# A change to a kernel

A Trainium2 kernel in raw Bass. Each change is traced through the code before it is run; then its result is given, and at the end why.

## The inputs

From the reference program:

~~~python
D_MODEL = 1024
BATCH = 1
SEQ = 256
DEPTH = 2
PLE_DIM = 256
ROPE_THETA = 500000.0
NORM_EPS = 1e-6
Q_BLOCK = 128
DA_HEADS = 4
DA_DQK = 64
DA_DV = 2 * DA_DQK
DA_ROT = DA_DQK // 4
SSD_HEADS = 8
SSD_HEADDIM = 64
SSD_DINNER = SSD_HEADS * SSD_HEADDIM
SSD_GROUPS = 2
SSD_DSTATE = 128
SSD_CONV = 4
SSD_CHUNK = 128
SSD_CONV_DIM = SSD_DINNER + 2 * SSD_GROUPS * SSD_DSTATE
GLA_HEADS = 4
GLA_DK = 64
GLA_DV = 128
GLA_GATE_RANK = 16
GLA_GATE_NORMALIZER = 16.0
GLA_CHUNK = 64
DA_WIDTH = DA_HEADS * DA_DV
GLA_WIDTH = GLA_HEADS * GLA_DV
MIX_WIDTH = DA_WIDTH + SSD_DINNER + GLA_WIDTH
D_FF = -(-8 * D_MODEL // (3 * 256)) * 256
IN_SIZES = (
    DA_HEADS * 2 * DA_DQK,
    DA_HEADS * 2 * DA_DQK,
    DA_WIDTH,
    SSD_DINNER,
    SSD_CONV_DIM,
    SSD_HEADS,
    GLA_HEADS * GLA_DK,
    GLA_HEADS * GLA_DK,
    GLA_WIDTH,
    GLA_WIDTH,
    GLA_GATE_RANK,
)
IN_COLS = sum(IN_SIZES)
IN_SPLITS = tuple(int(v) for v in np.cumsum(IN_SIZES)[:-1])
DEPTH_2 = 1
def setup_inputs(seed=0):
    out = dict(first_inputs(seed))
    for name, value in second_inputs(seed + 1).items():
        if name != "x":
            out[name + "_2"] = value
    return out
def setup_inputs(seed=0):
    import zlib
    import numpy as np
    out = dict(_drawn_inputs(seed))
    spreads = {}
    factors = {'da_q_norm': 3.383,
     'da_k_norm': 4.221,
     'da_lambda_q1': 2.843,
     'da_sub_norm': 3.709,
     'ssd_norm': 2.718,
     'gla_b_gate': 5.251,
     'gla_norm': 3.696,
     'norm1_g_2': 3.499,
     'hg_lower_bounds_2': 3.283,
     'hg_norm_g_2': 5.91,
     'conv_b_2': 3.985,
     'lru_b_r_2': 8.0,
     'lru_b_i_2': 7.051,
     'norm2_g_2': 3.295,
     'b_group_2': 4.441,
     'b_router_2': 5.323,
     'final_g_2': 2.818}
    for name, (base, spread) in spreads.items():
        noise = np.random.default_rng([zlib.crc32(name.encode()), seed]).standard_normal(out[name].shape)
        drawn = base * np.exp(spread * noise) if base else spread * noise
        out[name] = __import__('jax').numpy.asarray(drawn.astype(out[name].dtype))
    for name, factor in factors.items():
        out[name] = (out[name] * factor).astype(out[name].dtype)
    return out
~~~

## The kernel

This version passes the check below. Parts that the changes do not touch are left out, as marked.

~~~python
import math
from contextlib import ExitStack
import concourse.bass as bass
from concourse import mybir
import numpy as np
F32 = mybir.dt.float32
I32 = mybir.dt.int32
ACT = mybir.ActivationFunctionType
ALU = mybir.AluOpType
AX = mybir.AxisListType
P = 128
D = 1024
KD = D // P
SEQ = 256
# ... lines 15 to 17 left out
SLOT = 4096
NB = 3
NPS = 8
DA_H, DQK, DV, ROT = 4, 64, 128, 16
ROPE_THETA = 500000.0
SSD_H, SSD_P, SSD_N, SSD_G, CONV = 8, 64, 128, 2, 4
# ... lines 24 to 27 left out
KM = MIX // P
COL = dict(q=0, k=512, v=1024, z=1536, xbc=2048, dt=3072, gq=3080, gk=3336, gv=3592, gg=4104, lr=4616)
NM = 16
NTOK = NM + SEQ
# ... lines 32 to 39 left out
NXS = 8
# ... lines 41 to 50 left out
UNITS = 12
def unit_tiles(first, last):
    return [(("unit", u), 1) for u in range(first, last + 1)]
SECOND_TILES = (
    [("m1", 4), ("hf", 4), ("hq", 2)]
    + [tile for i in range(4) for tile in ((("lx", i), 2), (("lev", i), 2))]
# ... lines 57 to 63 stand in the diff
    first, n = {}, 0
    for name, count in [("cp", 2)]:
        first[name] = n
# ... lines 67 to 75 left out
        first[name] = n
        n += count
    return first, n
TILE, N_TILES = number_tiles()
TURN_TILE, ROUTE_TILE, RANK_TILE = (TILE["m2"], TILE["m2b"]), (TILE["rt"], TILE["rtb"]), (TILE["rk"], TILE["rkb"])
ROWS1 = 58
CP1 = dict(an=0, fn=8, cw=16, cb=48, gb=56)
CP2 = dict(n1=0, lb=8, cw=16, cb=48, br=56, bi=64, lam=72)
BC1 = dict(gq=(0, 64), gk=(64, 64), lq1=(128, 64), lk1=(192, 64), lq2=(256, 64), lk2=(320, 64),
           gsub=(384, 128), dtb=(512, 8), alog=(520, 8), dsk=(528, 8), ssdn=(536, 512), glan=(1048, 128))
NBC1 = 1176
BC2 = dict(hgn=(0, 512), fin=(512, 1024), bg=(1536, 4), brt=(1540, 32))
NBC2 = 1572
# ... lines 89 to 94 stand in the diff
def first_loads(d, layer):
    w = d["w_in"][layer].rearrange("(k p) n -> p k n", p=P)
    T = lambda name: TILE[name, layer]
    out = []
    def cols(c0, n, tile):
        out.append(([(0, KD, n, w[:, :, c0:c0 + n])], ("full", tile)))
    cols(COL["q"], 512, T("q") + 1)
# ... lines 102 to 125 left out
        out.append(([(0, n, D, v[:, k:k + n, :])], ("full", last_tile) if last_tile is not None and k + n == k_chunks else ("used",)))
def second_loads(d):
    w = d["w_in_2"][0].rearrange("(k p) n -> p k n", p=P)
    out = []
    def cols(c0, tile):
        out.append(([(0, KD, 512, w[:, :, c0:c0 + 512])], ("full", tile)))
    cols(512, TILE["hf"] + 3)
    cols(0, TILE["hq"] + 1)
    cols(2048, TILE["lx", 1] + 1)
    cols(2560, TILE["lx", 3] + 1)
    cols(1024, TILE["hi", 2])
    cols(1536, TILE["hog", 1])
    for i in range(2):
# ... lines 139 to 150 stand in the diff
    LOADS = first_loads(d, 0) + first_loads(d, 1) + second_loads(d)
    n, freed = 0, []
    for _, by in LOADS:
        if by[0] == "used":
            n += 1
            freed.append(("used", n))
        else:
            freed.append(by)
    N_LOADS = len(LOADS)
    assert len(first_loads(d, 0)) == LAYER_CHUNKS
    full_at, filled = [], [0] * NB
# ... lines 162 to 164 left out
    with ExitStack() as ctx:
        def sb(name, shape, dt=F32):
            return ctx.enter_context(nc.sbuf_tensor(name, shape, dt))
        sems = {}
        def sem(name):
            if name not in sems:
                sems[name] = ctx.enter_context(nc.semaphore(name))
            return sems[name]
        ring = sb("weights", [P, NB, SLOT])
        h = sb("h", [P, NT, D])
        hmeta = sb("h_meta", [P, D])
        xT = sb("xT", [P, KM, NTOK])
        xn = sb("xn", [P, NT, D])
# ... lines 178 to 211 left out
        psum = [ctx.enter_context(nc.psum_tensor(f"bank{i}", [P, 512], F32)) for i in range(NPS)]
# ... lines 213 to 250 left out
        mflat = mix[:, :, :].rearrange("p a b -> p (a b)")
# ... lines 252 to 272 left out
        lx = c.take(KD, NTOK + CONV - 1)
        ly = c.take(KD, SEQ)
        ga = c.take(KD, SEQ)
        gb = c.take(KD, SEQ)
        og = c.take(NT, 512)
# ... lines 278 to 290 left out
        xc = c.take(KD, NTOK)
        ra = c.take(KD, NTOK)
        iu = c.take(KD, NTOK)
        th = c.take(KD, NTOK)
        def heads(v):
            return v.rearrange("p (a b) -> p a b", a=HG_H)
        spare = arena[:, 22400 - SLOT:22400]
        wlev = [heads(mflat[:, 0:1024]), heads(spare[:, 0:1024])]
        qlev = [heads(mflat[:, 1024:2048]), heads(spare[:, 1024:2048])]
        klev = [heads(mflat[:, 2048:3072]), heads(spare[:, 2048:3072])]
        ket = heads(spare[:, 3072:3584])
        kem = heads(spare[:, 3584:4096])
        gel = spare[:, 0:2048].rearrange("p (a b) -> p a b", a=KD)
# ... lines 304 to 309 stand in the diff
        yE = c.take(D)
        pickw = c.take(NT, 2 * SL)
        pickT = c.take(NT * P)
        rank = c.take(NT, NE)
        pick = c.take(NT, P)
        assert c.at <= 22400 - SLOT
        hidE = mflat[:, 128:640]
# ... lines 317 to 325 left out
        first, second = s8[:, 8:10, :], s8[:, 10:12, :]
# ... lines 327 to 339 left out
        def slot(ch, k, n, off=0):
            return ring[:, ch % NB, off:off + k * n].rearrange("p (k n) -> p k n", k=k)
# ... lines 342 to 344 left out
            def next(self, name, by=1):
                self.seen[name] = self.seen.get(name, 0) + by
                return self.seen[name]
        def psum_full(tile):
            return sem(f"psum_full{tile % NPS}")
        def psum_free(tile):
            return sem(f"psum_free{tile % NPS}")
        def fills(tile):
            return tile // NPS + 1
        def chunk_full(ch):
            return sem(f"chunk_full{ch % NB}")
        def gate_up_blocks(ch):
            v = ring[:, ch % NB, :].rearrange("p (q k n) -> p q k n", q=2, k=KD)
            return lambda i, l: v[:, :, 4 * l:4 * l + 4, P * i:P * i + P]
# ... lines 359 to 364 stand in the diff
        def x_blocks(first):
            v = xT[:, first:first + 4, NM:NTOK].rearrange("p (a l) n -> p a l n", l=2)
            return lambda i, l: v[:, :, l, P * i:P * i + P]
# ... lines 368 to 385 left out
        def _(sp):
            sp.dma_start(h[:, :, :], d["x"][0].rearrange("(t p) n -> p t n", p=P)).then_inc(sem("x_loaded"), 16)
            for ch, (parts, _) in enumerate(LOADS):
                if ch >= NB:
                    kind, at = freed[ch - NB]
                    if kind == "used":
                        sp.wait_ge(sem("chunks_used"), at)
                    else:
                        sp.wait_ge(psum_full(at), fills(at))
                for off, k, nn, src, *part in parts:
                    dst = slot(ch, k, nn, off)
                    if part:
                        dst = dst[:, :, part[0][0]:part[0][1]]
                    sp.dma_start(dst, src).then_inc(sem(f"chunk_full{ch % NB}"), 16)
# ... lines 400 to 403 left out
            def expert_load(at, c6, pair):
# ... lines 405 to 408 left out
                sp.dma_start(expert_slot[at], v).then_inc(sem(f"expert_chunk{at}"), 16)
            def chunk_used(n, c6):
                if c6 < 2:
                    sp.wait_ge(sem("gate_full"), n + 1)
                elif c6 < 4:
                    sp.wait_ge(sem("up_full"), n + 1)
                else:
                    sp.wait_ge(sem("y_full"), n * 2 + 2)
            def ring_free(q):
                kind, at = freed[N_LOADS - NB + q]
                if kind == "used":
# ... lines 420 to 426 stand in the diff
            sp.wait_ge(sem("merged_ready"), 4)
            for i in range(2, 6):
                expert_load(i, i, 0)
# ... lines 430 to 437 left out
            for k in range(KE):
                for e in range(2):
                    i = 6 * PAIRS - 2 + e
                    sp.dma_start(expert_slot[i % NXS][:, D * k:D * k + D], wsrc[4 + e][NE - 2 + e][:, D * k:D * k + D]).then_inc(sem(f"last_down{k}"), 16)
            sp.wait_ge(sem("passes_ready"), 1)
# ... lines 443 to 451 left out
            for t in range(NT):
                sp.wait_ge(sem("xn_ready"), NT * (2 * DEPTH + 1) + t + 1)
                sp.dma_start(out[0, P * t:P * t + P, :], xn[:, t, :]).then_inc(sem("out_stored"), 16)
            sp.wait_ge(sem("out_stored"), 16 * NT)
# ... lines 456 to 531 left out
        def _(pe):
            n = Counts()
            mm = nc.tensor.matmul
            def claim(tile):
                if tile >= NPS:
                    pe.wait_ge(psum_free(tile - NPS), fills(tile - NPS))
                return psum[tile % NPS]
# ... lines 539 to 596 left out
                        ins.then_inc(sem("chunks_used"), 1)
                return ch + (k_chunks + 3) // 4
            def seven(tile, name, a, a_sum, w, w_sum, first, last):
                lhs, rhs = dict(p1=(a(0, 0), w(0, 0)), p2=(a(0, 1), w(1, 0)), p3=(a_sum(3), w(1, 1)), p4=(a(1, 1), w_sum(3)),
                                p5=(a_sum(0), w_sum(0)), p6=(a_sum(1), w_sum(1)), p7=(a_sum(2), w_sum(2)))[name]
# ... lines 602 to 613 left out
            for layer in range(DEPTH):
# ... lines 615 to 670 left out
                for i in range(3):
                    tile = T("xbT") + i
                    b = claim(tile)
                    for j in range(4 if i < 2 else 2):
                        src = cx[:, j, P * i:P * i + P] if i < 2 else cx[:, 4 + j, 0:P]
# ... lines 676 to 799 left out
                out(0, "p6", "p5", "p3").then_inc(sem("chunks_used"), 1)
# ... lines 801 to 804 left out
                out(0, "p4").then_inc(sem("sums_used"), 1)
                out(1, "p5", "p3").then_inc(sem("chunks_used"), 1)
# ... lines 807 to 813 left out
                out(1, "p7").then_inc(sem("chunks_used"), 1)
# ... lines 815 to 829 left out
                def gate_up(c, name):
                    w = gate_up_blocks(ch + c)
                    ws = lambda s_: wsum[:, c % 2, s_, :].rearrange("p (q k n) -> p q k n", q=2, k=4)
                    x = lambda l, j: xT[:, 4 * l:4 * l + 4, NM + P * j:NM + P * j + P]
                    lhs, rhs, place_ = dict(
                        p1=(w(0, 0), x(0, 0), 0), p2=(w(0, 1), x(1, 0), 1), p3=(ws(3), x(1, 1), 2), p5=(ws(0), xsum[:, 0], 3),
                        p6=(ws(1), xsum[:, 1], 4), p7=(ws(2), xsum[:, 2], 5), p4=(w(1, 1), xsum[:, 3], 6))[name]
# ... lines 837 to 894 left out
                            ins.then_inc(sem("chunks_used"), 1)
# ... lines 896 to 904 left out
                        ins.then_inc(sem("chunks_used"), 1)
# ... lines 906 to 925 left out
                        ins.then_inc(sem("chunks_used"), 1)
                gate(0, "p7").then_inc(sem("chunks_used"), 1)
# ... lines 928 to 954 left out
                    tile = TILE["lx", i] + j
# ... lines 956 to 1021 left out
            def unit_out(u):
                uc = unit_chunk[u]
                pe.wait_ge(chunk_full(uc), full_at[uc])
# ... lines 1025 to 1029 left out
                ins.then_inc(psum_full(TILE["unit", u]), 1)
# ... lines 1031 to 1047 left out
            r = ch + 2
            pe.wait_ge(chunk_full(r), full_at[r])
            for i, name in enumerate(("lr_r", "lr_i")):
                w = slot(r, LB, P, 1024 * i)
# ... lines 1052 to 1060 stand in the diff
            for m in range(KD):
                b = claim(TILE["ua"] + m // 2)
                o = 256 * (m % 2)
                for k in range(4):
                    ins = mm(b[:, o:o + 256], slot(ch, 4, D)[:, k, P * m:P * m + P], oaT[:, k, :], start=(k == 0), stop=(k == 3))
                if m % 2:
                    ins.then_inc(psum_full(TILE["ua"] + m // 2), 1)
            ch += 1
# ... lines 1069 to 1085 stand in the diff
                for half in range(2):
                    tile = TILE["wo2"] + 2 * t + half
                    b = claim(tile) if k == 0 else psum[tile % NPS]
                    ins = mm(b[:, :], mTt[:, k, P * t:P * t + P], w[:, k % 4, 512 * half:512 * half + 512], start=(k == 0), stop=(k == KD - 1))
# ... lines 1090 to 1104 left out
            def gather_first(t, q):
                pe.wait_ge(sem("first_pick_ready"), t + 1)
                for c4 in range(4):
                    ins = mm(moe_bank[2 + q][:, P * c4:P * c4 + P], xn[:, t, 512 * q + P * c4:512 * q + P * c4 + P], pick[:, t, :],
                             start=(t == 0 and c4 == 0), stop=(t == NT - 1), skip_group_check=True)
                if t == NT - 1:
                    ins.then_inc(sem("xs_full"), 1)
# ... lines 1112 to 1120 stand in the diff
                if k == 0:
                    rows_turned(0)
                if k == 2:
                    route_rows(0)
                if k == 3:
                    ins.then_inc(sem("chunks_used"), 1)
# ... lines 1127 to 1167 left out
            def landed(n, c6):
                if isinstance(n, int):
                    at, times = (6 * n + c6) % NXS, (6 * n + c6) // NXS + 1
                    if n < PAIRS - 1 or c6 < 4:
                        pe.wait_ge(sem(f"expert_chunk{at}"), 16 * times)
                else:
                    at = c6
# ... lines 1175 to 1258 left out
        def _(act):
# ... lines 1260 to 1279 left out
            for layer in range(DEPTH):
# ... lines 1281 to 1383 left out
                for t, half in ((0, 0), (0, 1), (1, 1), (1, 0)):
                    act.wait_ge(sem("gate_in"), n.next("gate_in"))
                    dst = sg[:, t, 512 * half:512 * half + 512]
# ... lines 1387 to 1392 left out
            for m in range(4):
                b = psum[(TILE["hf"] + m) % NPS]
                act.wait_ge(psum_full(TILE["hf"] + m), fills(TILE["hf"] + m))
                act.activation(fT[:, m, :], b[:, 0:NTOK], ACT.Sigmoid).then_inc(sem("f_sig"), 1)
                act.activation(kT[:, m, :], b[:, 0:NTOK], ACT.Sigmoid, scale=-1.0).then_inc(psum_free(TILE["hf"] + m), 1)
# ... lines 1398 to 1406 left out
                    tile = TILE["lx", i] + j
                    copy(lx[:, 2 * i + j, CONV - 1:], tile, psum[tile % NPS][:, 0:NTOK])
            def copy_unit(u):
                dst, func = ((ly, ACT.Copy), (ga, ACT.Sigmoid), (gb, ACT.Sigmoid))[u // 4]
                copy_pair(dst[:, 2 * (u % 4):2 * (u % 4) + 2, :], TILE["unit", u], func)
# ... lines 1412 to 1439 left out
            for name, dst, o in (("lr_r", ra, CP2["br"]), ("lr_i", iu, CP2["bi"])):
                for m in range(LB):
                    copy(dst[:, m, :], TILE[name] + m, psum[(TILE[name] + m) % NPS][:, 0:NTOK], ACT.Sigmoid, bias=cp2[:, o + m:o + m + 1])
# ... lines 1443 to 1445 left out
            act.activation(th, ra, ACT.Tanh, scale=-1.0).then_inc(sem("act_step"), 1)
            act.wait_ge(sem("act_step"), n.next("act_step"))
            act.activation(ra, ra, ACT.Exp).then_inc(sem("a_ready"), 1)
# ... lines 1449 to 1456 stand in the diff
                    copy(xT[:, 4 * half:4 * half + 4, NM + P * t:NM + P * t + P], tile,
                         psum[tile % NPS][:, :].rearrange("p (j t) -> p j t", j=4))
            act.wait_ge(sem("route_exp_asked"), 1)
# ... lines 1460 to 1480 left out
        def _(v):
            n = Counts()
            TT, TS, STT = nc.vector.tensor_tensor, nc.vector.tensor_scalar, nc.vector.scalar_tensor_tensor
            def bank(tile):
                return psum[tile % NPS]
            def rsqrt(cols, width):
                TS(st1[:, 0:cols], st1[:, 0:cols], 1.0 / width, EPS, ALU.mult, ALU.add).then_inc(sem("power_asked"), 1)
                v.wait_ge(sem("power_done"), n.next("power_done"))
            def sum_squares(t):
                nc.vector.tensor_tensor_reduce(out=xn[:, t, :], in0=h[:, t, :], in1=h[:, t, :], scale=1.0, scalar=0.0,
                                               op0=ALU.mult, op1=ALU.add, accum_out=st1[:, t:t + 1]).then_inc(sem("dve_step"), 1)
                v.wait_ge(sem("dve_step"), n.next("dve_step"))
                TS(st1[:, t:t + 1], st1[:, t:t + 1], 1.0 / D, EPS, ALU.mult, ALU.add).then_inc(sem("power_asked"), 1)
            def scaled(t):
                v.wait_ge(sem("power_done"), n.next("power_done"))
                TS(xn[:, t, :], h[:, t, :], st2[:, t:t + 1], None, ALU.mult).then_inc(sem("xn_ready"), 1)
# ... lines 1497 to 1508 left out
            def add_part(tile, t, half):
                k = tile + 2 * t + half
                dst = h[:, t, 512 * half:512 * half + 512]
# ... lines 1512 to 1514 left out
            def step():
                v.wait_ge(sem("dve_step"), n.next("dve_step"))
# ... lines 1517 to 1526 left out
                    k = self.tile("p1")
# ... lines 1528 to 1532 left out
                    TT(dst, a, b, ALU.add).then_inc(sem("dve_step"), 1)
# ... lines 1534 to 1552 left out
                TT(w_sum(0), w(0, 1), w(0, 0), ALU.subtract).then_inc(sem("dve_step"), 1)
                TT(a_sum(0), a(1, 0), a(1, 1), ALU.add).then_inc(sem("dve_step"), 1)
                v.wait_ge(sem("dve_step"), n.next("dve_step", 2))
                TT(w_sum(1), w(1, 1), w_sum(0), ALU.subtract).then_inc(sem("dve_step"), 1)
                TT(a_sum(1), a_sum(0), a(0, 0), ALU.subtract).then_inc(sem("dve_step"), 1)
                v.wait_ge(sem("dve_step"), n.next("dve_step", 2))
# ... lines 1559 to 1565 left out
                TT(s_, s_, ppv[:, t, 512 * half:512 * half + 512], ALU.mult).then_inc(sem("dve_step"), 1)
                step()
                TT(h_part(t, half), h_part(t, half), s_, ALU.add).then_inc(sem("dve_step"), 1)
# ... lines 1569 to 1574 left out
                                               op0=ALU.mult, op1=ALU.add, accum_out=part).then_inc(sem("dve_step"), 1)
                step()
                if begin:
                    TS(total, part, 1.0 / D, EPS, ALU.mult, ALU.add).then_inc(sem("dve_step"), 1)
# ... lines 1579 to 1615 left out
            for layer in range(DEPTH):
# ... lines 1617 to 1635 left out
                    nc.vector.tensor_copy(posf[:, :], pos[:, :]).then_inc(sem("dve_step"), 1)
                    v.wait_ge(sem("dve_step"), n.next("dve_step"))
                    TT(ang[:, :, :], posf[:, :].unsqueeze(2).to_broadcast([P, NT, 8]), frq[:, :].unsqueeze(1).to_broadcast([P, NT, 8]), ALU.mult).then_inc(sem("dve_step"), 1)
                    v.wait_ge(sem("dve_step"), n.next("dve_step"))
                    TS(angk[:, :, :], ang[:, :, :], 1.0 / (2 * math.pi), None, ALU.mult).then_inc(sem("dve_step"), 1)
                    v.wait_ge(sem("dve_step"), n.next("dve_step"))
                    TS(angk[:, :, :], angk[:, :, :], 12582912.0, None, ALU.add).then_inc(sem("dve_step"), 1)
                    v.wait_ge(sem("dve_step"), n.next("dve_step"))
                    TS(angk[:, :, :], angk[:, :, :], 12582912.0, None, ALU.subtract).then_inc(sem("dve_step"), 1)
                    v.wait_ge(sem("dve_step"), n.next("dve_step"))
                    for part in (6.28125, 0.0019350051879882812, 3.0199158e-07):
                        STT(ang[:, :, :], angk[:, :, :], -part, ang[:, :, :], ALU.mult, ALU.add).then_inc(sem("dve_step"), 1)
                        v.wait_ge(sem("dve_step"), n.next("dve_step"))
# ... lines 1649 to 1653 left out
                    TT(xn[:, t, :], tm[:, t, 0:1024], tm[:, t, 0:1024], ALU.mult).then_inc(sem("dve_step"), 1)
                    v.wait_ge(sem("dve_step"), n.next("dve_step"))
                    nc.vector.reduce_sum(st1[:, 16 * t:16 * t + 16], xn[:, t, :].rearrange("p (h d) -> p h d", d=DQK), axis=AX.X).then_inc(sem("dve_step"), 1)
                    v.wait_ge(sem("dve_step"), n.next("dve_step"))
# ... lines 1658 to 1660 left out
                    TT(qk[t], qk[t], st2[:, 16 * t:16 * t + 16].unsqueeze(2).to_broadcast([P, 16, DQK]), ALU.mult).then_inc(sem("dve_step"), 1)
                    v.wait_ge(sem("dve_step"), n.next("dve_step"))
                    for i, name in enumerate(("gq", "gk")):
                        TT(qk[t][:, 8 * i:8 * i + 8, :], qk[t][:, 8 * i:8 * i + 8, :],
                                bc1v(layer, name).unsqueeze(1).to_broadcast([P, 8, DQK]), ALU.mult).then_inc(sem("dve_step"), 1)
                        v.wait_ge(sem("dve_step"), n.next("dve_step"))
# ... lines 1667 to 1670 left out
                    TT(r[0], x1, c_, ALU.mult).then_inc(sem("dve_step"), 1)
                    v.wait_ge(sem("dve_step"), n.next("dve_step"))
                    TT(r[1], x2, s_, ALU.mult).then_inc(sem("dve_step"), 1)
                    v.wait_ge(sem("dve_step"), n.next("dve_step"))
                    TT(r[2], x2, c_, ALU.mult).then_inc(sem("dve_step"), 1)
                    v.wait_ge(sem("dve_step"), n.next("dve_step"))
                    TT(r[3], x1, s_, ALU.mult).then_inc(sem("dve_step"), 1)
                    v.wait_ge(sem("dve_step"), n.next("dve_step"))
                    TT(x1, r[0], r[1], ALU.subtract).then_inc(sem("dve_step"), 1)
                    v.wait_ge(sem("dve_step"), n.next("dve_step"))
# ... lines 1681 to 1691 left out
                        TS(cx[:, m, :], xbc[:, m, 0:SEQ], cpl[:, 16 + m:17 + m], cpl[:, 48 + m:49 + m], ALU.mult, ALU.add).then_inc(sem("dve_step"), 1)
                        v.wait_ge(sem("dve_step"), n.next("dve_step"))
                        for j in range(1, CONV):
                            STT(cx[:, m, :], xbc[:, m, j:j + SEQ], cpl[:, 16 + 8 * j + m:17 + 8 * j + m], cx[:, m, :], ALU.mult, ALU.add).then_inc(sem("dve_step"), 1)
                            v.wait_ge(sem("dve_step"), n.next("dve_step"))
                def scores_in(t):
                    o = P * t
                    for hp in range(2):
                        for comp in range(2):
# ... lines 1701 to 1703 left out
                            src = bank(k)[:, :].rearrange("p (j t) -> p j t", j=2)
                            dst = sc[t][:, 2 * i:2 * i + 2, :]
# ... lines 1706 to 1967 left out
                def gate_up_sums(c):
                    ch = layer * LAYER_CHUNKS + FFN_AT + c
                    w = gate_up_blocks(ch)
                    ws = lambda s_: wsum[:, c % 2, s_, :].rearrange("p (q k n) -> p q k n", q=2, k=4)
# ... lines 1972 to 1992 left out
                def down_sums(j):
# ... lines 1994 to 1997 left out
                    ws = lambda s_: wsum[:, (FFN_CHUNKS + j) % 2, s_, 0:512 * pairs].rearrange("p (a n) -> p a n", a=pairs)
# ... lines 1999 to 2005 left out
                def gate_up_out(c):
                    tile = T("ffn") + 4 * c - 2
                    part = lambda i: bank(tile + i // 2)[:, 256 * (i % 2):256 * (i % 2) + 256].rearrange("p (q n) -> p q n", q=2)
                    p1, p2, p3, p5, p6, p7, p4 = [part(i) for i in range(7)]
                    c11, c12, c21, c22 = [gu[:, c % 2, i, :, P * j:P * j + P] for i in range(2) for j in range(2)]
                    u2, u3, u4 = [us[:, i, :].rearrange("p (q n) -> p q n", q=2) for i in range(3)]
                    v.wait_ge(sem("p1_copied"), n.next("p1_copied"))
                    p1 = p1s[c % 2].rearrange("p (q n) -> p q n", q=2)
# ... lines 2014 to 2154 left out
            def level_out(i):
                for t in range(NT):
                    k = TILE["lev", i] + t
                    v.wait_ge(psum_full(k), fills(k))
                    src = bank(k)[:, :].rearrange("p (h l) -> p h l", h=4)
# ... lines 2160 to 2199 left out
            nc.vector.tensor_copy(S[:, 0], bank(k)[:, :].rearrange("p (h d) -> p h d", h=4)).then_inc(psum_free(k), 1)
# ... lines 2201 to 2203 left out
            for hh in range(HG_H):
                STT(S[:, 1, hh, :], S[:, 0, hh, :], wlev[1][:, hh, P - 1:P], bank(k)[:, P * hh:P * hh + P], ALU.mult, ALU.add).then_inc(sem("dve_step"), 1)
                v.wait_ge(sem("dve_step"), n.next("dve_step"))
            v.sem_inc(psum_free(k), 1)
            level_out(7)
            v.sem_inc(sem("inter_ready"), 1)
            def lru_conv(m0, m1):
                for i in range(m0 // 2, m1 // 2):
                    for j in range(2):
                        v.wait_ge(psum_free(TILE["lx", i] + j), fills(TILE["lx", i] + j))
                for m in range(m0, m1):
                    TS(xc[:, m, :], lx[:, m, 0:NTOK], cp2[:, 16 + m:17 + m], cp2[:, 48 + m:49 + m], ALU.mult, ALU.add).then_inc(sem("dve_step"), 1)
                    v.wait_ge(sem("dve_step"), n.next("dve_step"))
                    for j in range(1, CONV):
                        STT(xc[:, m, :], lx[:, m, j:j + NTOK], cp2[:, 16 + 8 * j + m:17 + 8 * j + m], xc[:, m, :], ALU.mult, ALU.add).then_inc(sem("dve_step"), 1)
                        v.wait_ge(sem("dve_step"), n.next("dve_step"))
            lru_conv(0, 6)
            for t in range(NT):
                k = TILE["ho"] + t
                v.wait_ge(psum_full(k), fills(k))
                nc.vector.tensor_copy(oa[:, t, :], bank(k)[:, :]).then_inc(psum_free(k), 1)
# ... lines 2225 to 2232 left out
            for t in range(NT):
# ... lines 2234 to 2241 left out
                TT(oa[:, t, :], oa[:, t, :], og[:, t, :], ALU.mult).then_inc(sem("dve_step"), 1)
                v.wait_ge(sem("dve_step"), n.next("dve_step"))
            v.sem_inc(sem("oa_ready"), 1)
            for t in range(NT):
                k = TILE["oaT"] + t
                v.wait_ge(psum_full(k), fills(k))
                nc.vector.tensor_copy(oaT[:, :, P * t:P * t + P], bank(k)[:, :].rearrange("p (j t) -> p j t", j=4)).then_inc(psum_free(k), 1)
# ... lines 2249 to 2254 stand in the diff
            v.wait_ge(sem("dve_step"), n.next("dve_step"))
            TS(gel, gel, 0.044715, 1.0, ALU.mult, ALU.add).then_inc(sem("dve_step"), 1)
            v.wait_ge(sem("dve_step"), n.next("dve_step"))
# ... lines 2258 to 2270 left out
            TT(ra, ra, lam8.unsqueeze(2).to_broadcast([P, 8, NTOK]), ALU.mult).then_inc(sem("loga_ready"), 1)
            v.wait_ge(sem("loga_ready"), n.next("loga_ready"))
            TT(xc, xc, iu, ALU.mult).then_inc(sem("dve_step"), 1)
# ... lines 2274 to 2276 left out
            v.wait_ge(sem("dve_step"), n.next("dve_step"))
            v.wait_ge(sem("a_ready"), n.next("a_ready"))
            TT(iu, ra, ra, ALU.mult).then_inc(sem("dve_step"), 1)
# ... lines 2280 to 2309 stand in the diff
                    v.wait_ge(psum_full(k), fills(k))
                    TT(xn[:, t, :].rearrange("p (k j) -> p k j", k=KD)[:, :, 64 * half:64 * half + 64],
                       h[:, t, 512 * half:512 * half + 512].rearrange("p (j k) -> p k j", k=KD),
                       bank(k)[:, :].rearrange("p (j k) -> p k j", k=KD), ALU.add).then_inc(sem("m2_ready"), 1)
                v.wait_ge(sem("m2_ready"), n.next("m2_ready", 2))
                add_part(TILE["wo2"], t, 0)
# ... lines 2316 to 2318 left out
                TS(st1[:, t:t + 1], st1[:, t:t + 1], 1.0 / D, EPS, ALU.mult, ALU.add).then_inc(sem("power_asked"), 1)
                add_part(TILE["wo2"], t, 1)
            def first_max(val, w, mx, hot, at):
# ... lines 2322 to 2326 left out
                nc.vector.tensor_reduce(at, eq, AX.X, ALU.min).then_inc(sem("dve_step"), 1)
                v.wait_ge(sem("dve_step"), n.next("dve_step"))
                TS(hot, order[:, 0:w], at, None, ALU.is_equal).then_inc(sem("dve_step"), 1)
                v.wait_ge(sem("dve_step"), n.next("dve_step"))
            def choice(t):
# ... lines 2332 to 2339 left out
                TS(penalty[:, t, :], group[:, t, :], 3e38, 3e38, ALU.mult, ALU.subtract).then_inc(sem("dve_step"), 1)
# ... lines 2341 to 2345 left out
                STT(masked[:, t, :], first[:, t, :], -3e38, masked[:, t, :], ALU.mult, ALU.add).then_inc(sem("dve_step"), 1)
                v.wait_ge(sem("dve_step"), n.next("dve_step"))
                first_max(masked[:, t, :], NE, sm[:, 4:5], second[:, t, :], sm[:, 5:6])
                TT(chosen[:, t, :], first[:, t, :], second[:, t, :], ALU.add).then_inc(sem("chosen_ready"), 1)
            def ranks(t):
# ... lines 2351 to 2353 left out
                TT(rank[:, t, :], bank(k)[:, 0:NE], chosen[:, t, :], ALU.mult).then_inc(sem("dve_step"), 1)
# ... lines 2355 to 2467 left out
            for half in range(2):
                for t in range(NT):
                    v.wait_ge(sem("sum_done"), NT * half + t + 1)
                    dst = h[:, t, 512 * half:512 * half + 512]
# ... lines 2472 to 2501 left out
~~~

## The check

Each version is built for the chip and then run in the instruction-level simulator with its race detector on. The run must end, and the outputs must be finite and agree with the reference within bounds. A version can fail by a data race, a semaphore race, a deadlock, NaN or inf, wrong values, a read of memory that it has not written, or a refusal by the build. The simulator fills memory that was never written with NaN and refuses most reads of bytes that still belong to an earlier tile.

## Change 1, to the kernel above

~~~diff
--- before.py
+++ after.py
@@ -57,7 +57,7 @@
     + [(("hi", 0), 1), (("lev", 4), 2), (("hi", 1), 1), (("lev", 5), 2), ("hkm", 1), ("hk0", 1), (("hi", 2), 1), (("lev", 6), 2),
        (("hog", 0), 1), ("hsm", 1), ("hs0", 1), (("lev", 7), 2), (("hog", 1), 1)]
     + unit_tiles(0, 0) + [("ho", 2)] + unit_tiles(1, 2) + [("oaT", 2)] + unit_tiles(3, 3) + [("lr_r", 8), ("lr_i", 8)]
-    + unit_tiles(4, 11) + [("ua", 4), ("ub", 4), ("wo2", 4),
+    + unit_tiles(4, 5) + [(("u7", c), 4) for c in range(3)] + [("ua", 4), (("u7", 3), 4), (("u7", 4), 4), ("wo2", 4),
        ("m2", 2), ("rt", 1), ("rk", 1), ("m2b", 2), ("rtb", 1), ("rkb", 1)]
 )
 def number_tiles():
@@ -89,6 +89,7 @@
 FFN_CHUNKS, DOWN_CHUNKS = KF // 2, (KF + 3) // 4
 OUT_AT, GATE_AT = 10, 10 + KM // 4 + KF // 2 + (KF + 3) // 4 + 1
 FFN_AT, DOWN_AT, LAYER_CHUNKS = 10 + KM // 4, 10 + KM // 4 + KF // 2, 10 + KM // 4 + KF // 2 + (KF + 3) // 4 + 1 + KD // 4
+UNIT_ORDER = ("p1", "p2", "p6", "p7", "p4", "p5", "p3")
 SEVEN = dict(p2=0, p1=1, p6=2, p5=3, p3=4, p7=5, p4=6)
 def lambda_init(layer):
     return 0.8 - 0.6 * math.exp(-0.3 * layer)
@@ -139,12 +140,13 @@
         cols(3072 + 512 * i, TILE["unit", 2 * i + 1])
     r = [(0, LB, P, d["lru_w_r_2"][0].rearrange("n i j -> i n j")), (1024, LB, P, d["lru_w_i_2"][0].rearrange("n i j -> i n j"))]
     out.append((r, ("full", TILE["lr_i"] + 7)))
-    for i in range(2, UNITS // 2):
-        cols(3072 + 512 * i, TILE["unit", 2 * i + 1])
+    cols(3072 + 512 * 2, TILE["unit", 5])
+    for i in range(3):
+        cols(3072 + 512 * (3 + i), TILE["u7", i] + 2)
     rows(out, d["w_up_a_2"][0], 4, TILE["ua"] + 3)
     v = d["w_up_b_2"][0].rearrange("(k p) n -> p k n", p=P)
     out.append(([(0, 4, D, v[:, 0:4, :])], ("used",)))
-    out.append(([(0, 4, D, v[:, 4:8, :])], ("full", TILE["ub"] + 3)))
+    out.append(([(0, 4, D, v[:, 4:8, :])], ("full", TILE["u7", 4] + 2)))
     rows(out, d["w_out_2"][0], KD, TILE["wo2"] + 3)
     return out
 def program(nc, d, out):
@@ -304,6 +306,13 @@
         oaT = mflat[:, 0:1024].rearrange("p (a b) -> p a b", a=4)
         mTt = mflat[:, 1024:3072].rearrange("p (a b) -> p a b", a=KD)
         oa = xn[:, 0, :].rearrange("p (a b) -> p a b", a=NT)
+        flat = lambda v: v.rearrange("p a b -> p (a b)")
+        unit_xsum = [flat(v)[:, 0:2048].rearrange("p (s k n) -> p s k n", s=4, k=4) for v in (lx, xc)]
+        unit_wsum = [[v.rearrange("p (m k n) -> p m k n", m=2, k=4) for v in buffers] for buffers in (
+            (spare[:, 2048:3072], spare[:, 3072:4096], flat(og), xn[:, 1, :]),
+            (spare[:, 0:1024], spare[:, 1024:2048], xn[:, 0, :], hmeta[:, :]))]
+        unit_p1 = [mflat[:, 1024:1280], mflat[:, 1280:1536], mflat[:, 1024:1280], flat(iu)[:, 0:256], flat(iu)[:, 256:512]]
+        unit_us = [v.rearrange("p (s m n) -> p s m n", s=3, m=2) for v in (mflat[:, 1536:2304], flat(iu)[:, 512:1280])]
         early_slot = arena[:, 22400 - SLOT:22400]
         arena_slots = arena[:, 0:4 * SLOT].rearrange("p (a b) -> p a b", a=4)
         c = Carve(4 * SLOT)
@@ -359,6 +368,15 @@
         def down_blocks(ch, pairs):
             v = slot(ch, 2 * pairs, D).rearrange("p (a l) n -> p a l n", l=2)
             return lambda l, j: v[:, :, l, 512 * j:512 * j + 512]
+        def unit_blocks(c, first):
+            if c < 3:
+                return lambda i, l: slot(first + c, KD, 512)[:, 4 * l:4 * l + 4, 256 * i:256 * i + 256].rearrange("p k (m n) -> p m k n", m=2)
+            o = 512 * (c - 3)
+            return lambda i, l: slot(first + 4 + l, 4, D)[:, :, o + 256 * i:o + 256 * i + 256].rearrange("p k (m n) -> p m k n", m=2)
+        def unit_x(c):
+            src = xT if c < 3 else th
+            return lambda l, j: src[:, 4 * l:4 * l + 4, NM + P * j:NM + P * j + P]
+        UNIT_AT = N_LOADS - 8
         MIX_AT = (8, 0, 4)
         def out_sums(j):
             return lambda s_: wsum[:, j % 2, s_, :].rearrange("p (a n) -> p a n", a=2)
@@ -420,7 +438,7 @@
                     sp.wait_ge(sem("chunks_used"), at)
                 else:
                     sp.wait_ge(psum_full(at), fills(at))
-            sp.wait_ge(sem("lru_ready"), 1)
+            sp.wait_ge(psum_full(TILE["u7", 4] + 3), fills(TILE["u7", 4] + 3))
             expert_load(0, 0, 0)
             ring_free(0)
             expert_load(1, 1, 0)
@@ -1052,9 +1070,32 @@
                 for m in range(LB):
                     b = claim(TILE[name] + m)
                     mm(b[:, 0:NTOK], w[:, m, :], xc[:, m, :], start=True, stop=True).then_inc(psum_full(TILE[name] + m), 1)
-            for u in range(4, UNITS):
+            for u in range(4, 6):
                 unit_out(u)
             ch += UNITS // 2 + 1
+            def unit_seven(c, *names):
+                w, x, xs = unit_blocks(c, UNIT_AT), unit_x(c), unit_xsum[c // 3]
+                ws = unit_wsum[c % 2]
+                for name in names:
+                    if name in ("p6", "p7", "p4"):
+                        pe.wait_ge(sem("unit_sums"), n.next("unit_sums"))
+                    if name == "p6" and c % 3 == 0:
+                        pe.wait_ge(sem("unit_xsums"), n.next("unit_xsums"))
+                    lhs, rhs = dict(p1=(w(0, 0), x(0, 0)), p2=(w(0, 1), x(1, 0)), p3=(ws[3], x(1, 1)), p4=(w(1, 1), xs[:, 3]),
+                                    p5=(ws[0], xs[:, 0]), p6=(ws[1], xs[:, 1]), p7=(ws[2], xs[:, 2]))[name]
+                    at = UNIT_ORDER.index(name)
+                    tile = TILE["u7", c] + at // 2
+                    b = claim(tile) if at % 2 == 0 else psum[tile % NPS]
+                    o = 256 * (at % 2)
+                    for m in range(2):
+                        for k in range(4):
+                            ins = mm(b[:, o + P * m:o + P * m + P], lhs[:, m, k, :], rhs[:, k, :], start=(k == 0), stop=(k == 3))
+                    if at % 2 or at == 6:
+                        ins.then_inc(psum_full(tile), 1)
+                return ins
+            for c in range(3):
+                pe.wait_ge(chunk_full(UNIT_AT + c), full_at[UNIT_AT + c])
+                unit_seven(c, *UNIT_ORDER)
             for i in range(2):
                 pe.wait_ge(psum_free(TILE["oaT"] + i), fills(TILE["oaT"] + i))
             pe.wait_ge(chunk_full(ch), full_at[ch])
@@ -1069,17 +1110,10 @@
             pe.wait_ge(sem("lru_ready"), n.next("lru_ready"))
             for part in range(2):
                 pe.wait_ge(chunk_full(ch + part), full_at[ch + part])
-                for m in range(KD):
-                    tile = TILE["ub"] + m // 2
-                    b = claim(tile) if part == 0 and m % 2 == 0 else psum[tile % NPS]
-                    o = 256 * (m % 2)
-                    for k in range(4):
-                        ins = mm(b[:, o:o + 256], slot(ch + part, 4, D)[:, k, P * m:P * m + P], th[:, 4 * part + k, NM:NTOK],
-                                 start=(part == 0 and m % 2 == 0 and k == 0), stop=(part == 1 and k == 3), skip_group_check=True)
-                    if part and m % 2:
-                        ins.then_inc(psum_full(tile), 1)
-                if part == 0:
-                    ins.then_inc(sem("chunks_used"), 1)
+            unit_seven(3, *UNIT_ORDER)
+            unit_seven(4, "p1", "p2", "p6")
+            unit_seven(4, "p7").then_inc(sem("chunks_used"), 1)
+            unit_seven(4, "p4", "p5", "p3")
             ch += 2
             def out_rows(t, k):
                 w = slot(ch + k // 4, 4, D)
@@ -1112,9 +1146,12 @@
             for k in range(KD):
                 if k % 4 == 0:
                     pe.wait_ge(chunk_full(ch + k // 4), full_at[ch + k // 4])
-                if k % 2 == 0:
+                if k == 0:
                     pe.wait_ge(sem("merged_ready"), n.next("merged_ready"))
+                if k == 4:
+                    pe.wait_ge(sem("merged_ready"), n.next("merged_ready", 2))
                 out_rows(0, k)
+            pe.wait_ge(sem("merged_ready"), n.next("merged_ready"))
             pe.wait_ge(sem("wrt_ready"), 1)
             for k in range(KD):
                 ins = out_rows(1, k)
@@ -1449,8 +1486,20 @@
             copy_unit(4)
             act.wait_ge(sem("sq_ready"), n.next("sq_ready"))
             act.activation(th, th, ACT.Sqrt).then_inc(sem("sq_done"), 1)
-            for u in range(5, UNITS):
-                copy_unit(u)
+            copy_unit(5)
+            def unit_p1_copy(c):
+                tile = TILE["u7", c]
+                act.wait_ge(psum_full(tile), fills(tile))
+                act.activation(unit_p1[c], psum[tile % NPS][:, 0:256], ACT.Copy).then_inc(sem("unit_p1_copied"), 1)
+            def unit_sigmoid(c):
+                dst = (ga[:, 4:8, :], gb[:, 0:4, :], gb[:, 4:8, :])[c]
+                act.wait_ge(sem("unit_ready"), n.next("unit_ready"))
+                act.activation(dst, dst, ACT.Sigmoid).then_inc(sem("unit_gates"), 1)
+            unit_p1_copy(0)
+            unit_p1_copy(1)
+            for c in range(3):
+                unit_sigmoid(c)
+                unit_p1_copy(2 + c)
             for t in range(NT):
                 for half in range(2):
                     tile = TURN_TILE[t] + half
@@ -2249,6 +2298,57 @@
             TT(wrt[:, :, :], wrt[:, :, :], g2c[:, :].unsqueeze(2).to_broadcast([P, KD, NG + NE]), ALU.mult).then_inc(sem("wrt_ready"), 1)
             lru_conv(6, KD)
             v.sem_inc(sem("xc_ready"), 1)
+            def unit_x_sums(i):
+                x, xs = unit_x(3 * i), unit_xsum[i]
+                TT(xs[:, 0], x(0, 1), x(0, 0), ALU.subtract).then_inc(sem("dve_step"), 1)
+                step()
+                TT(xs[:, 1], x(1, 1), xs[:, 0], ALU.subtract).then_inc(sem("dve_step"), 1)
+                step()
+                TT(xs[:, 2], x(1, 1), x(0, 1), ALU.subtract).then_inc(sem("dve_step"), 1)
+                TT(xs[:, 3], x(1, 0), xs[:, 1], ALU.subtract).then_inc(sem("unit_xsums"), 1)
+                v.wait_ge(sem("dve_step"), n.next("dve_step"))
+            def unit_w_sums(c):
+                w, ws = unit_blocks(c, UNIT_AT), unit_wsum[c % 2]
+                for ch in ((UNIT_AT + c,) if c < 3 else (UNIT_AT + 4, UNIT_AT + 5)):
+                    v.wait_ge(chunk_full(ch), full_at[ch])
+                TT(ws[0], w(1, 0), w(1, 1), ALU.add).then_inc(sem("dve_step"), 1)
+                step()
+                TT(ws[1], ws[0], w(0, 0), ALU.subtract).then_inc(sem("unit_sums"), 1)
+                TT(ws[2], w(0, 0), w(1, 0), ALU.subtract).then_inc(sem("unit_sums"), 1)
+                v.wait_ge(sem("unit_sums"), n.next("unit_sums", 2))
+                TT(ws[3], w(0, 1), ws[1], ALU.subtract).then_inc(sem("unit_sums"), 1)
+                n.next("unit_sums")
+            def unit_results(c, dst, ready):
+                tile = TILE["u7", c]
+                part = lambda i: bank(tile + i // 2)[:, 256 * (i % 2):256 * (i % 2) + 256].rearrange("p (m n) -> p m n", m=2)
+                p1, p2, p6, p7, p4, p5, p3 = [part(i) for i in range(7)]
+                p1 = unit_p1[c].rearrange("p (m n) -> p m n", m=2)
+                u2, u3, u4 = [unit_us[c // 3][:, i] for i in range(3)]
+                c11, c12, c21, c22 = [dst[:, 2 * i:2 * i + 2, P * j:P * j + P] for i in range(2) for j in range(2)]
+                v.wait_ge(sem("unit_p1_copied"), c + 1)
+                TT(c11, p1, p2, ALU.add).then_inc(psum_free(tile), 1)
+                v.wait_ge(psum_full(tile + 1), fills(tile + 1))
+                TT(u2, p1, p6, ALU.add).then_inc(sem("dve_step"), 1)
+                step()
+                TT(u3, u2, p7, ALU.add).then_inc(sem("dve_step"), 1)
+                step()
+                v.wait_ge(psum_full(tile + 2), fills(tile + 2))
+                TT(c21, u3, p4, ALU.add).then_inc(sem("dve_step"), 1)
+                step()
+                v.wait_ge(psum_free(tile), fills(tile))
+                ready(0)
+                TT(u4, u2, p5, ALU.add).then_inc(psum_free(tile + 2), 1)
+                v.wait_ge(psum_free(tile + 2), fills(tile + 2))
+                TT(c22, u4, p7, ALU.add).then_inc(psum_free(tile + 1), 1)
+                v.wait_ge(psum_full(tile + 3), fills(tile + 3))
+                TT(c12, u4, p3, ALU.add).then_inc(psum_free(tile + 3), 1)
+                for i in (1, 3):
+                    v.wait_ge(psum_free(tile + i), fills(tile + i))
+                ready(1)
+            def unit_done(j):
+                if j:
+                    v.sem_inc(sem("unit_ready"), 1)
+            unit_x_sums(0)
             for u in range(4):
                 v.wait_ge(psum_free(TILE["unit", u]), fills(TILE["unit", u]))
             TT(gel, ly, ly, ALU.mult).then_inc(sem("dve_step"), 1)
@@ -2280,30 +2380,42 @@
             v.wait_ge(sem("dve_step"), n.next("dve_step"))
             STT(th, iu, 1.0, th, ALU.add, ALU.mult).then_inc(sem("sq_ready"), 1)
             v.wait_ge(sem("sq_ready"), n.next("sq_ready"))
+            unit_w_sums(0)
             v.wait_ge(sem("sq_done"), n.next("sq_done"))
             TT(xc, xc, th, ALU.mult).then_inc(sem("dve_step"), 1)
             v.wait_ge(sem("dve_step"), n.next("dve_step"))
+            unit_w_sums(1)
             for m in range(KD):
                 nc.vector.tensor_tensor_scan(th[:, m, :], ra[:, m, :], xc[:, m, :], 0.0, ALU.mult, ALU.add).then_inc(sem("dve_step"), 1)
                 v.wait_ge(sem("dve_step"), n.next("dve_step"))
+            unit_results(0, ga[:, 4:8, :], unit_done)
             STT(th[:, :, NM:], th[:, :, NM:], 0.5, ly, ALU.mult, ALU.mult).then_inc(sem("lru_ready"), 1)
             v.wait_ge(sem("lru_ready"), n.next("lru_ready"))
+            unit_w_sums(2)
+            unit_results(1, gb[:, 0:4, :], unit_done)
+            unit_x_sums(1)
+            unit_results(2, gb[:, 4:8, :], unit_done)
+            unit_w_sums(3)
+            for i in range(2):
+                u = TILE["unit", 4 + i]
+                v.wait_ge(psum_free(u), fills(u))
             for i in range(4):
+                if i == 2:
+                    v.wait_ge(sem("unit_gates"), 1)
                 k = TILE["ua"] + i
                 v.wait_ge(psum_full(k), fills(k))
-                u = TILE["unit", 4 + i]
-                v.wait_ge(psum_free(u), fills(u))
                 TT(ga[:, 2 * i:2 * i + 2, :], ga[:, 2 * i:2 * i + 2, :], bank(k)[:, :].rearrange("p (m t) -> p m t", m=2), ALU.mult).then_inc(psum_free(k), 1)
                 v.wait_ge(psum_free(k), fills(k))
-            for i in range(4):
-                k = TILE["ub"] + i
-                v.wait_ge(psum_full(k), fills(k))
-                u = TILE["unit", 8 + i]
-                v.wait_ge(psum_free(u), fills(u))
-                TT(gb[:, 2 * i:2 * i + 2, :], gb[:, 2 * i:2 * i + 2, :], bank(k)[:, :].rearrange("p (m t) -> p m t", m=2), ALU.mult).then_inc(psum_free(k), 1)
-                v.wait_ge(psum_free(k), fills(k))
-                TT(mTt[:, 2 * i:2 * i + 2, :], ga[:, 2 * i:2 * i + 2, :], gb[:, 2 * i:2 * i + 2, :], ALU.add).then_inc(sem("merged_ready"), 1)
+            unit_w_sums(4)
+            v.wait_ge(sem("unit_gates"), 3)
+            def merge(e, j):
+                at = lambda x: x[:, 4 * e:4 * e + 4, P * j:P * j + P]
+                TT(at(mTt), at(mTt), at(gb), ALU.mult).then_inc(sem("dve_step"), 1)
+                step()
+                TT(at(mTt), at(mTt), at(ga), ALU.add).then_inc(sem("merged_ready"), 1)
                 v.wait_ge(sem("merged_ready"), n.next("merged_ready"))
+            for e in range(2):
+                unit_results(3 + e, mTt[:, 4 * e:4 * e + 4, :], lambda j: merge(e, j))
             def rows_merged(t):
                 for half in range(2):
                     k = TILE["wo2"] + 2 * t + half
~~~

### Trace

1. Hunks in order.
 - `SECOND_TILES`: units 6 to 11 and `ub` become five `u7` groups of 4 tiles, with `ua` between groups 2 and 3.
 - `UNIT_ORDER` is new.
 - `second_loads`: three chunks are freed by `u7,i + 2`; the second `ub` chunk is freed by `u7,4 + 2`.
 - New views: `unit_xsum` (lx, xc), `unit_wsum` (spare, og, xn, hmeta), `unit_p1` and `unit_us` (mflat, iu).
 - `unit_blocks`, `unit_x` and `UNIT_AT` are new.
 - sp: the first expert load waits on the last `u7` tile instead of `lru_ready`.
 - PE: `unit_seven` replaces the products; `merged_ready` is waited as 1, 3, 4.
 - ACT: p1 copies and sigmoids replace unit copies.
 - Vector: sums, results and merges.

2. Loads. The last eight chunks are u7 0, 1, 2, `ua`, `ub` (two) and `w_out` (two), so `UNIT_AT = N_LOADS - 8` names the first. `slot(first + 4 + l, ...)` gives the two `ub` chunks, and l selects contraction rows 512l to 512l+511. `ch += UNITS // 2 + 1` still moves 7: two unit chunks, the recurrent weights, unit 5's chunk and three u7 chunks.

3. Algebra. With A = w(i,l) and B = x(l,j): ws0=A21+A22, ws1=ws0-A11, ws2=A11-A21, ws3=A12-ws1; xs0=B12-B11, xs1=B22-xs0, xs2=B22-B12, xs3=B21-xs1. p4 = A22·xs3 has the sign that fits `TT(c21, u3, p4, ALU.add)`. u2=p1+p6, u3=u2+p7, u4=u2+p5; c11=p1+p2, c12=u4+p3, c22=u4+p7. These are the right four blocks. Output `dst[:, 2*i:2*i+2, P*j:...]` matches weight columns 256i+128m.

4. PSUM layout. `UNIT_ORDER` puts p1,p2 | p6,p7 | p4,p5 | p3 in four tiles, and `part(i)` unpacks them in that order. The matmuls accumulate k=0..3 per 128 columns, one group after another. Does the next group's start flag in the same bank damage a finished one? The Trainium skill's PSUM page says the first matmul clears status bits, not data, so finished values stay.

5. Bank reuse. Let T be u7,0's first tile. T-2 and T-1 are units 4 and 5; u7,2 at T+8 needs T freed by results(0); ua at T+12 needs T+4 from results(1); u7,3 at T+16 needs T+8 from results(2); u7,4 at T+20 needs ua freed; wo2 at T+24 needs u7,3. Each tile gets one free increment: c11, c22, u4, c12. ACT's p1 read shares a bank with the p2 read, but c11 waits for `unit_p1_copied`.

6. Does the ACT order deadlock? It runs p1(0), p1(1), sig(0), p1(2), sig(1), p1(3), sig(2), p1(4). Vector reaches results(0) after `unit_w_sums(0)` and `(1)`, so PE can finish both groups. sig(0) needs results(0); p1(2) needs `unit_w_sums(1)` and freed T. p1(3) needs PE past ua and results(2), neither of which needs p1(3). The vector ua loop needs gates 1 only for i=2. The later wait for gates 3 needs p1(3) and sig(2), while p1(4) needs ua freed, already done. No cycle.

7. DMA waits. `unit_w_sums(3)` waits for chunks UNIT_AT+4 and +5 before ua is consumed by vector. With three slots they replace UNIT_AT+1 and +2, freed by u7,1+2 and u7,2+2, and both groups are complete in results(2). They do not wait for ua. `w_out` chunk 0 replaces ua's chunk after `ua + 3` is full.

8. Can a load overwrite weights vector still reads? Tile+2 is filled after p4, whose PE wait is the third `unit_sums`, so ws3 is done; p5 and p3 use no raw weights. For the first `ub` chunk, `chunks_used` fires at p7 of group 4. By its second sum wait ws1 and ws2 are complete, and w(0,0), w(1,0) have no later reader. w(0,1) and w(1,1) sit in the other chunk, released by tile+2.

9. That p7 instruction gets `psum_full` inside `unit_seven` and then `chunks_used`. Is a double increment refused? Existing `gate(0, "p7").then_inc(sem("chunks_used"), 1)` suggests the same shape, but its body is left out; no printed line shows a limit.

10. Sum counts. PE takes 1, 2, 3 per group. Vector takes `next("unit_sums", 2)` then an extra `next`, so group 1 waits for 5, correctly. xs2 carries `dve_step`, while `unit_xsums` rides xs3; p7 still waits a later `unit_sums`, issued after vector waited for xs2.

11. Reuse of sum buffers. Set 0 is rewritten in `unit_w_sums(2)`, after results(0) waited for p3 full; set 1 in (3) after results(1); set 0 in (4) after results(2). og is last read in the oa product, which is waited; xn[:,0] held oa, whose transposes are full before oaT is copied. lx is free after `lru_conv(6, KD)`; xc after the waited scans. gel's last readers and earlier hmeta use are left out.

12. Sizes: lx flat is 8·275=2200, xc 8·272=2176, both above 2048; iu 2176 covers 1280. Operands keep three free dims and one PSUM input each.

13. mflat. p1(2) reuses p1(0)'s bytes after `unit_ready` 1, signalled after all results(0) waits. p1(3) overwrites iu after `sq_ready`, which follows iu's last read. results(3) writes mTt over p1 and `unit_us[0]`, whose last readers completed in results(2); its own scratch is in iu.

14. Merge. `ready(0)` runs after c21's step and the wait on `psum_free(tile)` for c11; `ready(1)` after c22 and c12. Increment order is (e0,j0), (e0,j1), (e1,j0), (e1,j1). PE needs rows 0-3 of token half 0 at 1, rows 4-7 at 3, half 1 at 4. This matches the waits exactly.

15. Expert loads. The first load, if into spare, now waits for the last u7 product, after the last PE read of `unit_wsum[0]`. Arena loads wait for `merged_ready` 4, when ga, gb, iu and th have no readers. `expert_slot` and `moe_bank` definitions are left out; later tiles shift by 10, two banks modulo 8, and nothing printed shows a fixed bank clash.

16. No fault was found on printed lines. The riskiest new access is vector reading ring weights while sp refills them, closed by `pe.wait_ge(sem("unit_sums"), ...)` before p4 and p7. The forecast is a pass, with residual doubt in unseen bank and scratch definitions.

Verdict before the run: it passes the check (chance of passing: 77 in 100).

### Result

The version was refused by the build.

~~~text
AssertionError: I-4463: 2 semaphore updates (psum_full7, chunks_used) on one instruction; bass accepts 1. The compiler would reject chunks_used. Put chunks_used on a later instruction.
  line 2611, in kernel: program(nc, d, out)
  line 549, in program: @block.tensor
  line 1115, in _: unit_seven(4, "p7").then_inc(sem("chunks_used"), 1)
~~~

## Trying a fix

Step 9 raised this and left it open: at index 3 `unit_seven` attaches `psum_full7`, then line 1115 adds `chunks_used`, while bass accepts 1 update. The release must follow p7's second sum wait. p4, index 4, comes later and carries no `psum_full`. No other `unit_seven` call chains an increment.

~~~diff
--- before.py
+++ after.py
@@ -1113,6 +1113,7 @@
             unit_seven(3, *UNIT_ORDER)
             unit_seven(4, "p1", "p2", "p6")
-            unit_seven(4, "p7").then_inc(sem("chunks_used"), 1)
-            unit_seven(4, "p4", "p5", "p3")
+            unit_seven(4, "p7")
+            unit_seven(4, "p4").then_inc(sem("chunks_used"), 1)
+            unit_seven(4, "p5", "p3")
             ch += 2
             def out_rows(t, k):
~~~

p4's last matmul has no other update, so `chunks_used` fits there and its count is unchanged. p4 waits for the third `unit_sums`, by which time every vector read of the first `ub` chunk is done, and no wait of p4 depends on the load being released. The build stopped in the tensor block, so the scalar and vector code may still hide a fault, as may fixed PSUM banks after the tile shift. These weigh more than the patch. Chance of passing: 80 in 100.

The patched version passed the check.

The run confirms that moving `chunks_used` to the last matmul of p4 cures the fault for the check, and the rest of the change passes with it; the patched version was not run on a chip. It keeps all seven products and gives up one thing: the first `ub` chunk is released one product later. Of the products after p7, p4 alone carries no `psum_full`.

## Why change 1 failed

The rule, one semaphore update per instruction, comes from the build's message. Before the change the `ub` loop kept it by its two passes: `chunks_used` was posted under `if part == 0:` and `psum_full(tile)` under `if part and m % 2:`, so no matmul took both. `unit_seven` returns an instruction that may already hold an update, and the call line does not show that.

On a chip. The build refuses this version, so no program exists and nothing reaches a chip.

The trace in hindsight. Step 9 went wrong. It found the exact instruction and both updates, asked whether a double increment is refused, and closed on "no printed line shows a limit", leaning on `gate(0, "p7").then_inc(sem("chunks_used"), 1)`, whose body is left out. That line shows only that a returned instruction may take `chunks_used`, not that it already held an update.

The printed code hinted the other way. The removed `ub` loop splits the two signals, and the `ua` loop puts one update on an instruction. In the vector code `v.sem_inc(psum_free(k), 1)` is a separate instruction after `STT` instructions that already post `dve_step`.

Step 16 then named the vector reads of the ring weights as the riskiest point, while the open question of step 9 decided the case. Step 8, on when that chunk may be refilled, holds, and the patched version rests on it.

To carry over. When a helper returns its last instruction and the caller chains `then_inc` on it, evaluate the helper's own conditional `then_inc` for that exact argument: bass accepts one semaphore update per instruction.
